# A change to a kernel

A Trainium2 kernel in Tile. Each change is traced through the code before it is run; then its result is given, and at the end why.

## The inputs

From the reference program:

~~~python
D_MODEL = 2048
BATCH = 1
SEQ = 256
DEPTH = 2
N_META = 16
EPS = 1e-6
ATT_HEADS = 8
QK_NOPE = 128
QK_ROPE = 64
V_DIM = 128
Q_LORA = 512
KV_LORA = 256
ROPE_THETA = 10000.0
Q_BLOCK = 128
ATT_WIDTH = ATT_HEADS * V_DIM
SSM_GROUP = 16
SSM_WIDTH = D_MODEL - ATT_WIDTH
SSM_GROUPS = SSM_WIDTH // SSM_GROUP
SSM_STATE = 64
DT_MIN = 1e-3
DT_MAX = 1e-1
MIX_WIDTH = ATT_WIDTH + SSM_WIDTH
IN_COLS = Q_LORA + KV_LORA + QK_ROPE + SSM_WIDTH
D_FF = 5632
N_EXPERTS = 8
TOP_K = 2
D_FF_EXPERT = 1408
N_DENSE = (DEPTH + 1) // 2
N_MOE = DEPTH // 2
kernel_name = "hybrid_mla_s5_moe_encoder"
F32 = jnp.float32
~~~

The reference program's inputs, by name, type and shape:

~~~text
x: float32 [1, 256, 2048]
meta_tokens: float32 [16, 2048]
mix_norm: float32 [2, 2048]
w_in: float32 [2, 2048, 1856]
q_norm: float32 [2, 512]
w_uq: float32 [2, 512, 1536]
kv_norm: float32 [2, 256]
w_ukv: float32 [2, 256, 2048]
ssm_lambda_re: float32 [2, 2, 64, 64]
ssm_lambda_im: float32 [2, 2, 64, 64]
ssm_log_step: float32 [2, 2, 64]
ssm_b_re: float32 [2, 2, 64, 64, 16]
ssm_b_im: float32 [2, 2, 64, 64, 16]
ssm_c_re: float32 [2, 2, 64, 16, 64]
ssm_c_im: float32 [2, 2, 64, 16, 64]
ssm_d: float32 [2, 1024]
ssm_w_glu: float32 [2, 1024, 1024]
attn_out_norm: float32 [2, 1024]
ssm_out_norm: float32 [2, 1024]
w_out: float32 [2, 2048, 2048]
ffn_norm: float32 [2, 2048]
dense_w_gate: float32 [1, 2048, 5632]
dense_w_up: float32 [1, 2048, 5632]
dense_w_down: float32 [1, 5632, 2048]
moe_router: float32 [1, 2048, 8]
moe_w_gate: float32 [1, 8, 2048, 1408]
moe_w_up: float32 [1, 8, 2048, 1408]
moe_w_down: float32 [1, 8, 1408, 2048]
final_norm: float32 [2048]
~~~

## The kernel

This version passes the check below. Parts that the changes do not touch are left out, as marked.

~~~python
import math
from contextlib import ExitStack
import numpy as np
import concourse.bass as bass
import concourse.tile as tile
from concourse import mybir
F32 = mybir.dt.float32
F32R = mybir.dt.float32r
I32 = mybir.dt.int32
AF = mybir.ActivationFunctionType
OP = mybir.AluOpType
AX = mybir.AxisListType
D, L, NMETA = 2048, 272, 16
KD = D // 128
# ... lines 15 to 18 left out
NE, FE, FET = 8, 1408, 11
NG = 64
NC = 68
TC = 4
NQ = NG // 2
# ... lines 24 to 30 stand in the diff
PACEV, PACEW = 12000.0, 12000.0
AHEADF = 1
DEEP = 1
PTV = 2
LEAD = {"prep0": 800.0, "v0": 1200.0, "w0": 1350.0, "scan0": 1200.0,
        "prep1": 400.0, "v1": 800.0, "w1": 700.0, "scan1": 1200.0, "gate": 2125.0}
RAW_BUFS, SPL_BUFS = 5, 3
BLK = 1024
KTS = [(0, 128), (128, 128), (256, 16)]
QSCALE = 192.0 ** -0.5
MLOW, MTOK, MTRI, MIO = 0, 64, 72, 200
# ... lines 42 to 47 left out
GN = {"mix": 0, "ffn": 16, "q": 32, "kv": 36, "att": 38, "ssm": 46}
# ... lines 49 to 54 left out
class Arena:
# ... lines 56 to 58 left out
    def get(self, shape, p=128, top=False):
        w = int(np.prod(shape))
        w2 = (w + 15) // 16 * 16
        gaps, at = [], 0
        for a, b in sorted(self.live) + [(self.n, self.n)]:
            if a - at >= w2:
                gaps.append((at, a))
            at = max(at, b)
        assert gaps, ("arena full", shape, self.n, sorted(self.live))
        at = gaps[-1][1] - w2 if top else gaps[0][0]
        self.live.append((at, at + w2))
        self.peak = max(self.peak, sum(b - a for a, b in self.live))
        v = self.t[:p, at:at + w]
        if len(shape) > 1:
            names = " ".join(f"d{i}" for i in range(len(shape)))
            v = v.rearrange(f"p ({names}) -> p {names}", **{f"d{i}": s for i, s in enumerate(shape)})
        return Held(self, (at, at + w2), v)
    def room(self, *ws):
        live = list(self.live)
        for w in ws:
# ... lines 79 to 86 left out
            live.append((at, at + w))
        return True
class Held:
# ... lines 90 to 93 left out
    def free(self):
        self.arena.live.remove(self.span)
class Top:
    def __init__(self, arena):
        self.a = arena
    def get(self, shape, p=128):
        return self.a.get(shape, p, top=True)
class Ring:
    def __init__(self, arena, n, shape, p=128):
# ... lines 103 to 108 left out
    def free(self):
        for h in self.h:
            h.free()
class Stream:
    def __init__(self, nc, s, blocks, raw, wh, wl):
        self.nc, self.s, self.b, self.wh, self.wl = nc, s, blocks, wh, wl
        self.raw, self.room, self.buf = raw, [(t, len(blocks)) for t in raw], {}
# ... lines 116 to 118 left out
        self.old, self.turn, self.quiet = None, 0, False
    def ring(self, lo, i):
        if i < self.turn:
            r = self.old[lo]
            return r[i % len(r)][:, :self.b[i][1]]
        r = (self.wh, self.wl)[lo]
        return r[(i - self.turn) % len(r)][:, :self.b[i][1]]
    def deeper(self, wh, wl):
        assert self.old is None
        n = self.turn = self.nh
        self.old = self.wh, self.wl
        self.wh, self.wl = ([x] + [r[(n + j) % len(r)] for j in range(len(r))]
                            for x, r in ((wh, self.wh), (wl, self.wl)))
# ... lines 132 to 135 left out
    def place(self):
        while self.nr < self.nd and (self.cur - self.hold > self.nr if self.b[self.nr][2] else self.nl > self.nr):
            self.room.append(self.buf.pop(self.nr))
# ... lines 139 to 147 left out
    def high(self):
        i = self.nh
        if not self.b[i][2]:
            self.nc.scalar.activation(self.ring(0, i), self.src(i), AF.Copy)
        self.nh += 1
    def low(self):
        i = self.nl
        if not self.b[i][2]:
            self.nc.vector.tensor_tensor(self.ring(1, i), self.src(i),
                                         self.ring(0, i).bitcast(F32), op=OP.subtract)
        self.nl += 1
    def start(self):
        for _ in self.raw:
            self.load()
    def tend(self):
        m, n = self.s.m, len(self.b)
        now = self.s.now() + (-1e9 if self.quiet else self.slack)
        if self.nl < self.nh and (self.b[self.nl][2] or m.ready(self.ring(0, self.nl)) <= now + 300):
            self.low()
        if self.nh < min(n, self.nd, self.cur + len(self.wh) - self.hold):
            if self.b[self.nh][2] or (m.clear(self.ring(0, self.nh)) <= now
                                      and m.ready(self.src(self.nh)) <= now):
                self.high()
        while self.nd < n:
            p = self.place()
            if p is None or m.clear(p) > now + 500:
                break
            self.load()
    def take(self, n, hold=0):
        self.hold = hold
        if self.cur < 0 or self.off + n > self.b[self.cur][1]:
            assert self.cur < 0 or self.off == self.b[self.cur][1]
            self.cur += 1
            self.off = 0
            while self.nl <= self.cur:
                while self.nd <= self.cur:
                    self.load()
                if self.nh <= self.cur:
                    self.high()
                self.low()
        self.tend()
        i, a = self.cur, self.off
        self.off += n
        if self.b[i][2]:
# ... lines 192 to 200 stand in the diff
    def where(self, ap):
        tn = ap.tensor
        name = tn.name
        key = (name, ap.offset, tuple(tuple(x) for x in ap.ap))
        if key in self.units:
            return self.units[key]
        if name not in self.mem:
            if isinstance(tn, bass.DRamTensorHandle):
                self.mem[name] = None
            else:
                n = int(np.prod(tn.shape))
# ... lines 212 to 214 left out
        else:
            pat = [tuple(x) for x in ap.ap]
            n, off = self.mem[name][2], ap.offset
            sb = bass.MemoryType.DRAM not in str(ap.space)
            if sb:
                row = n // tn.shape[0]
# ... lines 221 to 229 left out
            for i, (st, c) in enumerate(pat):
                if st == 0 or c == 1:
                    continue
                if i == len(pat) - 1 and st == 1:
                    run = c
                    continue
# ... lines 236 to 239 left out
            if u[-1] - u[0] == len(u) - 1:
                u = slice(int(u[0]), int(u[-1]) + 1)
# ... lines 242 to 253 left out
    def run(self, eng, cost, ins, outs, name=""):
# ... lines 255 to 259 left out
        for ap in outs:
            n, u = self.where(ap)
            if u is not None:
                w, r, _ = self.mem[n]
                t = max(t, r[u].max())
                if eng != "PE":
                    t = max(t, w[u].max())
        if eng == "PE" and t:
# ... lines 268 to 284 left out
    def dma(self, q, out, *ins):
# ... lines 286 to 289 left out
        t = max(t, self.t["DGE"]) if q != "pool" else t
        e = t + (500.0 if q != "pool" else 600.0)
        self.q[q] = e
        if q != "pool":
            self.t["DGE"] = e
        d = max(self.t["DMA"], e + 650.0) + size_all(out) / 90.0
        self.t["DMA"] = d
        self.mark("DMA", d, ins, [out])
        if self.log is not None:
            self.log.append(("DMA", d - size_all(out) / 90.0, d, "dma"))
        return d + 960.0
def size_all(ap):
    n = 1
    for x in ap.shape:
        n *= x
    return n
def size(ap):
    n = 1
    for x in ap.shape[1:]:
        n *= x
    return n
class Eng:
    def __init__(self, eng, model, tag, cost):
        self.eng, self.m, self.tag, self.cost = eng, model, tag, cost
    def __getattr__(self, name):
        f = getattr(self.eng, name)
        if name == "dma_start":
            def d(out, in_):
                f(out, in_)
                return self.m.dma(self.tag, out, in_)
            return d
        if name == "indirect_dma_start":
            def x(**k):
                f(**k)
                self.m.dma(self.tag, k["out"], k["in_"], k["in_offset"].ap)
            return x
        if self.cost is None:
            return f
        def g(*a, **k):
            ops = [x for x in a if isinstance(x, bass.AP)]
            ins = ops[1:] + [x for n, x in k.items() if isinstance(x, bass.AP) and n != "accum_out"]
            outs = ops[:1] + ([k["accum_out"]] if "accum_out" in k else [])
            self.m.run(self.tag, self.cost(name, ops, k), ins, outs, name)
            return f(*a, **k)
        return g
def psum(ap):
    return bass.MemoryType.PSUM in str(ap.space)
def pe_cost(name, a, k):
    n = size(a[0])
# ... lines 339 to 342 left out
    return 2 * max(107.0, n / 1.2 + 2)
def dve_cost(name, a, k):
    n = size(a[0]) if name != "tensor_reduce" else size(a[1])
    f = 65.0 + (63.0 if any(psum(x) for x in a) else 0.0)
# ... lines 347 to 352 stand in the diff
        m = sched.m
        self.vector = Eng(nc.vector, m, "DVE", dve_cost)
        self.scalar = Eng(nc.scalar, m, "ACT", act_cost)
# ... lines 356 to 361 stand in the diff
    def __init__(self):
        self.m = Model()
        self.side = []
        self.lead = dict(LEAD)
        self.idle = 0
# ... lines 367 to 372 stand in the diff
            return w()
        return self.now() >= w
    def now(self):
        return self.m.t["PE"]
    def add(self, gen, urgent=None):
        self.side.append([gen, None, urgent])
# ... lines 379 to 385 left out
    def run(self, gen=None):
        main = [gen, None] if gen is not None else None
        while True:
# ... lines 389 to 396 left out
            for t in list(self.side):
                if t[2] and not t[2]():
                    continue
                while self.ready(t[1]):
# ... lines 401 to 412 left out
            if not did:
                self.m.t["PE"] += 100.0
# ... lines 415 to 418 left out
    def where(self, tasks):
        out = []
        for g, w in tasks:
            while getattr(g, "gi_yieldfrom", None) is not None:
                g = g.gi_yieldfrom
            out.append((g.__name__, g.gi_frame.f_lineno if g.gi_frame else None, w))
        return out
    def soon(self, margin=600.0):
        return max(self.m.t["DVE"], self.m.t["ACT"]) + margin
class Kern:
    def __init__(self, ctx, tc, A, out, dbg=None):
# ... lines 430 to 432 left out
        self.pp = ctx.enter_context(tc.tile_pool(name="persist", bufs=1))
        ps = ctx.enter_context(tc.tile_pool(name="psum", bufs=1, space=bass.MemoryType.PSUM))
# ... lines 435 to 439 left out
        self.escr = [dp.tile([NG, 16, 112], F32, name=f"escr{l}") for l in range(2)]
# ... lines 441 to 443 left out
        self.xtok = dp.tile([256, D], F32, name="xtok")
        self.h = self.pp.tile([128, KD, L], F32, name="h")
# ... lines 446 to 449 left out
        self.XH = self.pp.tile([128, KD, L], F32R, name="XH")
        self.XL = self.pp.tile([128, KD, L], F32R, name="XL")
        self.Wt = self.pp.tile([128, 1280], F32, name="Wp")
        self.Wp = self.Wt[:, :2 * (TC + 2) * NG].rearrange("p (r s g) -> p r s g", r=2, s=TC + 2)
        self.L8 = self.pp.tile([128, 2, 2, NG], F32, name="L8")
# ... lines 455 to 457 left out
        raw = [self.pp.tile([128, BLK], F32, name=f"raw{i}") for i in range(RAW_BUFS)]
        wh = [self.pp.tile([128, BLK], F32R, name=f"wh{i}") for i in range(SPL_BUFS)]
        wl = [self.pp.tile([128, BLK], F32R, name=f"wl{i}") for i in range(SPL_BUFS)]
        self.S = Stream(nc, self.s, self.blocks(), raw, wh, wl)
        self.pend = []
        self.nsq = self.nsum = 0
        self.acc = None
# ... lines 465 to 477 left out
    def grab(self):
        yield lambda: len(self.avail) > 0
        if self.patient:
            yield lambda: len(self.avail) > 0 and self.s.m.clear(self.avail[0]) <= self.s.now() + 200
        return self.avail.pop(0)
    def drop(self, bank):
        self.avail.append(bank)
# ... lines 485 to 492 left out
        return Arena(p.tile([128, n], dtype, name="fa" if dtype == F32 else "ra"), n)
    def arenas(self, ctx, f32, f32r):
        return self.arena(ctx, f32, F32), self.arena(ctx, f32r, F32R)
    def blocks(self):
# ... lines 497 to 503 stand in the diff
        def add(ap):
            for i in range(ap.shape[0]):
                out.append((ap[i], ap.shape[2], False))
        add(A["w_moe_g"][0, 8:16])
# ... lines 508 to 515 left out
    def rdy(self, *aps):
        return self.s.m.ready(*aps) + 200.0
# ... lines 518 to 525 left out
    def gemm(self, ps, kt, xh, xl, wait=None):
        nc = self.nc
        for k in range(kt):
            if wait:
                yield wait(k)
            self.flush_ready()
            if xl is None:
                nc.tensor.matmul(ps, self.S.take(128), xh(k), start=(k == 0), stop=(k == kt - 1))
                yield None
                continue
            wh, wl = self.S.take(128)
            nc.tensor.matmul(ps, wh, xh(k), start=(k == 0), stop=False)
            nc.tensor.matmul(ps, wh, xl(k), start=False, stop=False)
            nc.tensor.matmul(ps, wl, xh(k), start=False, stop=(k == kt - 1))
            yield None
    def sq_acc(self, ps, src, width, k, kt, acc=None):
        n = src.shape[-1]
        self.nsq += 1
        while self.pend and self.nsq - self.nsum > 2:
            self.pend.pop(0)[0]()
        if acc is not None:
            acc = acc[:, :n]
            if k == 0:
                self.flush()
        s = acc if acc is not None and k == 0 else self.sq.next()[:, :n]
        self.nc.scalar.activation(s, src, AF.Square, scale=float(width ** -0.5))
        def add():
            self.nsum += 1
            self.nc.tensor.matmul(ps[:, :n], self.ones, s, start=(k == 0), stop=(k == kt - 1))
        def total():
            self.nsum += 1
            self.nc.tensor.matmul(ps[:, :n], self.ones, acc, start=True, stop=True)
        def join():
            self.nsum += 1
            if k:
                self.nc.vector.tensor_tensor(acc, acc, s, op=OP.add)
            if k == kt - 1:
                self.nsq += 1
                self.later(total, acc)
        self.later(add if acc is None else join, s)
    def later(self, f, *aps):
        self.pend.append((f, aps))
    def flush(self, n=0):
        while len(self.pend) > n:
            self.pend.pop(0)[0]()
    def flush_ready(self):
        while self.pend and self.rdy(*self.pend[0][1]) <= self.s.now():
            self.pend.pop(0)[0]()
    def rstd(self, ps, n, dst):
        self.flush()
        self.nc.scalar.activation(dst, ps[:, :n], AF.Sqrt, bias=self.eps[:, 0:1])
        self.nc.vector.reciprocal(dst, dst)
    def summed(self):
        while self.nsum < self.nsq:
            want = self.nsq
            def done():
                self.flush_ready()
                return self.nsum >= want
# ... lines 584 to 591 left out
    def hilo(self, hi, lo, src, g, now=False):
        self.nc.scalar.activation(hi, src, AF.Copy, scale=g)
        def low():
            self.nc.vector.scalar_tensor_tensor(lo, src, g, hi.bitcast(F32), op0=OP.mult, op1=OP.subtract)
        if now:
            low()
        else:
            self.later(low, hi)
    def gain(self, l, name, k):
        c = l * GNL + GN[name] + k
        return self.gn[:, c:c + 1]
    def feed_on(self, l, name, ks, c0, ps):
        for k in ks:
            src = self.h[:, k, c0:]
            hi, lo = self.XH[:, k, c0:], self.XL[:, k, c0:]
            g = self.gain(l, name, k)
            yield lambda: self.nsq - self.nsum < 3
            self.nc.scalar.activation(hi, src, AF.Copy, scale=g)
            self.sq_acc(ps, src, D, k, KD, self.acc)
            yield self.s.m.ready(hi)
            self.nc.vector.scalar_tensor_tensor(lo, src, g, hi.bitcast(F32), op0=OP.mult, op1=OP.subtract)
            self.fed = k + 1
    def feed(self, l, name, k, c0, ps):
        src = self.h[:, k, c0:]
        self.hilo(self.XH[:, k, c0:], self.XL[:, k, c0:], src, self.gain(l, name, k))
        self.sq_acc(ps, src, D, k, KD, self.acc)
    def start(self):
        nc, A = self.nc, self.A
        self.eye = self.cst[:, CE:CE + 16]
        nc.gpsimd.dma_start(self.cst, A["cst"])
        nc.vector.memset(self.ones, 1.0)
        nc.vector.memset(self.eps[:, 0:1], EPS)
        nc.vector.memset(self.eps[:, 1:2], math.pi / 2)
        nc.gpsimd.memset(self.Wt, 0.0)
        nc.scalar.dma_start(self.gn, A["gn"])
        nc.scalar.activation(self.tmp.next()[:, :1], self.eps[:, 0:1], AF.Sin)
        for a, b, n in ((0, 2, 1), (2, 4, 0), (4, 8, 1), (8, 12, 1), (12, 16, 2)):
            nc.scalar.dma_start(self.h[:, a:b], A["hT"][:, a:b])
            for _ in range(n):
                self.S.load()
    def exp_(self, l, F, x, shape, need_m1):
        nc = self.nc
        n, r, a, p = (F.get(shape, 64) for _ in range(4))
# ... lines 635 to 637 left out
        nc.vector.tensor_scalar(n.ap, n.ap, mag, None, op0=OP.subtract)
# ... lines 639 to 646 left out
        e = F.get(shape, 64)
        nc.vector.scalar_tensor_tensor(e.ap, a.ap, 1.0, p.ap, op0=OP.add, op1=OP.mult)
        m = None
        if need_m1:
            m = F.get(shape, 64)
            nc.vector.tensor_tensor(m.ap, a.ap, p.ap, op=OP.mult)
            nc.vector.scalar_tensor_tensor(m.ap, p.ap, -1.0, m.ap, op0=OP.add, op1=OP.add)
        for t in (n, r, a, p):
            t.free()
        return e, m
    def prep(self, l, F):
        nc, A = self.nc, self.A
        TT, V = nc.vector.tensor_tensor, nc.vector
        F = Top(F)
# ... lines 661 to 665 left out
        dt, _ = yield from self.exp_(l, F, par[:, 256:258], [2], False)
# ... lines 667 to 671 left out
        TT(v2(a.ap), v2(lre), dtb, op=OP.mult)
        TT(v2(th.ap), v2(lim), dtb, op=OP.mult)
# ... lines 674 to 677 left out
        V.tensor_scalar(k.ap, k.ap, mag, None, op0=OP.subtract)
# ... lines 679 to 689 left out
        nc.scalar.activation(sh.ap, th.ap, AF.Sin, scale=0.5)
        nc.scalar.activation(cs.ap, k.ap, AF.Sin, scale=-1.0, bias=self.eps[:64, 1:2])
        yield f"prep{l}"
        P = F.get([2, TC + 1, 2, 128], 64)
# ... lines 694 to 696 left out
        TT(t1.ap, em1.ap, cs.ap, op=OP.mult)
        TT(t2.ap, sh.ap, sh.ap, op=OP.mult)
        V.scalar_tensor_tensor(dr.ap, t2.ap, -2.0, t1.ap, op0=OP.mult, op1=OP.add)
        TT(li, e.ap, sn.ap, op=OP.mult)
# ... lines 701 to 704 left out
        TT(t1.ap, lre, lre, op=OP.mult)
        TT(t2.ap, lim, lim, op=OP.mult)
        TT(den.ap, t1.ap, t2.ap, op=OP.add)
# ... lines 708 to 710 left out
        TT(t1.ap, dr.ap, lre, op=OP.mult)
        TT(t2.ap, li, lim, op=OP.mult)
        TT(t1.ap, t1.ap, t2.ap, op=OP.add)
        TT(br.ap, t1.ap, den.ap, op=OP.mult)
        TT(t1.ap, li, lre, op=OP.mult)
        TT(t2.ap, dr.ap, lim, op=OP.mult)
        TT(t1.ap, t1.ap, t2.ap, op=OP.subtract)
        TT(bi.ap, t1.ap, den.ap, op=OP.mult)
# ... lines 719 to 806 left out
        TT = self.nc.vector.tensor_tensor
        yield self.rdy(pb, bt)
        yield f"v{l}"
        TT(v, pb, bt, op=OP.mult)
# ... lines 811 to 836 left out
        st = self.st
# ... lines 838 to 843 left out
        st = self.st
# ... lines 845 to 856 left out
    def ssm_x(self, l, F):
        nc, st = self.nc, self.st
# ... lines 859 to 870 left out
        for qb in range(4):
# ... lines 872 to 874 left out
            for q in range(0, 8, VG):
# ... lines 876 to 878 left out
                for i in range(VG):
# ... lines 880 to 888 left out
                    nc.scalar.activation(X[0:64, :, :, g::NQ].rearrange("p s r h -> p r h s"),
                                         ps[0:64, :, :, 0:NC - 1], AF.Copy)
                    nc.scalar.activation(X[64:128, ::-1, :, g::NQ].rearrange("p s r h -> p r h s"),
                                         ps[64:128, :, :, 1:NC], AF.Copy)
# ... lines 893 to 895 left out
    def ssm_scan(self, l, F):
        nc, st = self.nc, self.st
        TT = nc.vector.tensor_tensor
# ... lines 899 to 901 left out
        t1, t2 = F.get([2, NG], top=True), F.get([2, NG], top=True)
# ... lines 903 to 908 left out
        t1.free()
        t2.free()
        st["tX"] = self.rdy(X.ap)
        self.flags.add(("scan", l))
    def ssm_h(self, l, F):
        nc, st = self.nc, self.st
# ... lines 915 to 922 left out
        for T in TORD:
            for a in (0, 4):
# ... lines 925 to 928 left out
                nc.scalar.activation(t[0:64, :, :, 1:NC],
                                     X[0:64, :, :, g:g + 4].rearrange("p s r g -> p g r s"), AF.Copy)
                nc.vector.tensor_copy(t[64:128, :, :, 0:NC - 1],
                                      X[64:128, ::-1, :, g:g + 4].rearrange("p s r g -> p g r s"))
                st["hq"].append((t, self.rdy(t)))
# ... lines 934 to 940 stand in the diff
        ns = (2 * 2 * G * S * 16, 2 * 256, 2 * G * 128, 2 * G * S * 16, G * S * 16, NG, G * 16)
        n = sum((x + 15) // 16 * 16 for x in ns)
        yield lambda: F.room(n)
        own = F.get([n], top=True)
# ... lines 945 to 948 left out
        d2, Dd = f.get([NG], 16), f.get([G, 16], 16)
# ... lines 950 to 952 left out
        def load(g0, n, ring, name):
            t = ring.next()
            w = t.shape[2] * t.shape[3]
# ... lines 956 to 962 left out
        def toep(b, w):
# ... lines 964 to 974 left out
            nc.scalar.activation(e, ps, AF.Copy)
            self.drop(bank)
            yield self.rdy(e)
            g0 = first(b)
# ... lines 979 to 987 stand in the diff
                                  e[0:16, :, 0:TC].rearrange("p g s c -> p g (s c)"))
                nc.sync.dma_start(rows(self.escr[l], off, [[112, 16], [16 * 112, G], [1, x]]),
                                  e[32:48, :, 2:S - 1].rearrange("p g s c -> p g (s c)"))
                kept["e"] += 1
# ... lines 992 to 994 left out
        def spread(T):
            hf, qb = divmod(T, 4)
            for j in range(TC):
                nc.sync.dma_start(rows(self.mscr[l], (qb * 128 + 64 * hf + j) * 512, [[TC * 512, 16], [64, 8], [1, 64]]),
# ... lines 999 to 1001 left out
        for b in range(NB):
            if pace:
                yield self.s.now() + pace
# ... lines 1005 to 1009 left out
            w = rw.next()
            yield self.s.m.clear(w)
            def p(r):
                return (self.Wp[:, r, :, g0:g0 + G].rearrange("p s (g o) -> p s g o", o=1)
# ... lines 1014 to 1030 stand in the diff
                dst = self.wscr[l][T].rearrange("p (a r m) -> p a r m", a=8 // G, r=2)
                nc.sync.dma_start(dst[:, g0 % 8 // G], w[:, :, 1:TC + 1].rearrange("p r s g c -> p r (s g c)"))
                kept["w"] += 1
                if (g0 + G) % 8 == 0:
                    self.tW[l].add(T)
# ... lines 1036 to 1040 left out
            if (b + 1) * G % 8 == 0 and (b + 1) * G // 8 + 1 < NG // 8:
# ... lines 1042 to 1046 left out
        own.free()
    def ssm_w(self, l, F):
        st = self.st
# ... lines 1050 to 1053 left out
        rw, rm = Ring(F, 3, [8 // GW[l], 2, TC, GW[l], 16]), Ring(F, 2, [8, 16 * TC])
# ... lines 1055 to 1067 left out
    def ssm_y(self, l, F):
        nc, st = self.nc, self.st
        q0 = NMETA if l else 0
        N, k0 = L - q0, q0 // TC
        yield self.has("scan", l)
        yield lambda: "rh" in st and self.R is not None and F.room(8 * N, 512, 512) and self.R.room(8 * N, 8 * N)
        R = self.R
        g_ = st["g"] = F.get([8, N], top=True)
        gh, gl = st["gh"], st["gl"] = R.get([8, N]), R.get([8, N])
        ry = Ring(F, 2, [TC, 8, 16], NC)
        idn = self.cst[:NC, CI:CI + NC]
        def turn(T, y, t):
            yield t
            bank = yield from self.grab()
            ps = bank[:, :L].rearrange("p (t k) -> p t k", t=TC)
            for j in range(TC):
                nc.tensor.transpose(ps[:, j], y[:, j].rearrange("p g c -> p (g c)"), idn)
            nc.scalar.activation(g_[:, T].rearrange("p (k t) -> p t k", t=TC), ps[:, :, k0:], AF.Gelu_apprx_tanh)
            self.drop(bank)
            nc.scalar.activation(gh[:, T], g_[:, T], AF.Copy)
            yield self.rdy(gh[:, T])
            nc.vector.tensor_tensor(gl[:, T], g_[:, T], gh[:, T].bitcast(F32), op=OP.subtract)
            st["nT"] += 1
        st["nT"] = 0
        for i, T in enumerate(TORD):
# ... lines 1093 to 1098 left out
            ps = bank[:NC].rearrange("p (g t c) -> p g t c", g=8, t=TC)
# ... lines 1100 to 1117 left out
        for r in (ry, st["rh"], st["U"], st["X"]) + st["rw"]:
            r.free()
        self.flags.add(("Y", l))
    def ahead(self, l, F):
        yield from self.prep(l, F)
        def put_v(b, v):
            n = VG * 256
            a = b * n % 1024
            def put():
                self.nc.sync.dma_start(self.vscr[b * n // 1024][:, a:a + n], v.rearrange("p g r m -> p (g r m)"))
                kept.append(b)
            self.post(put, v)
        kept = []
        def pace(b):
            return self.s.now() + PACEV * VG / 4, lambda: len(kept) >= b
# ... lines 1133 to 1138 left out
        ps = bank[:, :n]
# ... lines 1140 to 1145 left out
    def latent(self, l, ps, n, src, hi, lo, name, kt, r):
# ... lines 1147 to 1153 left out
        if hi is None:
            for m in range(kt):
                V.scalar_tensor_tensor(src[:, m], src[:, m], self.gain(l, name, m), r, op0=OP.mult, op1=OP.mult)
# ... lines 1157 to 1161 left out
        for m in range(kt):
            self.nc.scalar.activation(hi[:, m, :n], src[:, m], AF.Copy, scale=self.gain(l, name, m))
        for m in range(kt):
            yield self.rdy(hi[:, m, :n])
            V.scalar_tensor_tensor(lo[:, m, :n], src[:, m], self.gain(l, name, m), hi[:, m, :n].bitcast(F32),
                                   op0=OP.mult, op1=OP.subtract)
        self.st["t" + name] = self.rdy(lo[:, :, :n])
        self.flags.add((name, l))
    def mixer(self, l, F, R, swap=None):
        nc = self.nc
        TT = nc.vector.tensor_tensor
        q0 = NMETA if l else 0
        N = L - q0
        XH, XL = self.XH, self.XL
        raw = l == 0
        E = R if raw else F
        self.R = None if raw else R
        st = self.st = {"sc": 0, "nu": 0}
        add = self.s.add
        add(self.attention(l, F, N, q0))
        add(self.ssm_x(l, F), (lambda: st["sc"] >= XHEAD) if l else None)
        add(self.ssm_scan(l, F))
        add(self.ssm_h(l, F))
        add(self.ssm_y(l, F))
        add(self.ssm_w(l, F))
# ... lines 1187 to 1205 stand in the diff
            self.flags.add(("u", l, T))
        rin_r = r_in.ap.rearrange("p (k j) -> p j k", j=TC)[:, ::-1]
        pre = []
# ... lines 1209 to 1221 stand in the diff
                ps = pre.pop(0)
            else:
                ps = self.psum("m")[:, :L]
                yield from self.gemm(ps, KD, *x)
            yield self.has("r_in", l)
            yield lambda: st["nu"] >= i - 1
            ue = rue.next()
            TT(ue, ps.rearrange("p (k j) -> p j k", j=TC)[:, ::-1], rin_r, op=OP.mult)
            self.post(lambda: put_u(T, ue), ue)
        for i, T in enumerate(TORD):
            yield from u_tile(i, T)
        if raw:
            cqh, cql, ckh, ckl = cqf, None, ckf, None
# ... lines 1235 to 1239 left out
        cq, ck = pair(cqh, cql), pair(ckh, ckl, slice(0, L))
        def ap(t):
            return None if t is None or raw else t.ap
        nq = self.psum("n")
        for m in range(4):
            ps = self.psum("m")[:, :N]
            yield from self.gemm(ps, KD, *xq)
            if m == 0:
                rue.free()
            TT(cqf[:, m], ps, r_in[:, q0:], op=OP.mult)
            self.sq_acc(nq, cqf[:, m], 512, m, 4, acc)
        rq, rk = F.get([N]), F.get([L])
        add(self.latent(l, nq, N, cqf.ap, ap(cqh), ap(cql), "q", 4, rq.ap))
        nk = self.psum("n")
        for m in range(2):
            ps = self.psum("m")[:, :L]
# ... lines 1256 to 1272 stand in the diff
        vv, v3 = E.get([2, 1024]), E.get([2, 128])
        nq = 2 if raw else 1 + DEEP
        rqn, rkn = Ring(F, nq, [N]), Ring(F, nq, [L])
        st["kpe"], st["qr"], st["vv"], st["v3"] = kpe, qr, vv, v3
        st["rings"] = Ring(E, 6 if raw else 2 + 2 * DEEP, [L]), Ring(F, 2, [3, N]), Ring(E, 8, [4])
# ... lines 1278 to 1284 left out
        for m in range(4):
            ps = self.psum("m")[:, :N]
            yield from self.gemm(ps, 4, *cq)
            yield lambda: m < 2 or m - 2 in st["rope"]
            t = rqr.next()
            nc.scalar.activation(t, ps, AF.Copy)
            add(self.rope(qr[:, m], t, q0, N, lambda m=m: roped(m)))
        yield st["tkv"]
        w = [self.S.take(1024, k) for k in range(2)]
        for i, (a, n) in enumerate(KTS):
            for c in range(2):
                ps = self.psum("m")
                for k in range(2):
                    if raw:
# ... lines 1299 to 1301 left out
                        continue
                    wh, wl = w[k][0][:, c * 512:c * 512 + 512], w[k][1][:, c * 512:c * 512 + 512]
                    nc.tensor.matmul(ps, ckh[:, k, a:a + 128], wh, start=(k == 0), stop=False)
                    nc.tensor.matmul(ps, ckl[:, k, a:a + 128], wh, start=False, stop=False)
                    nc.tensor.matmul(ps, ckh[:, k, a:a + 128], wl, start=False, stop=(k == 1))
                    yield None
                if i < 2:
                    nc.scalar.activation(vv[:, i, c * 512:c * 512 + 512], ps, AF.Copy)
                    continue
                for j in range(4):
                    nc.scalar.activation(v3[32 * j:32 * j + n, c], ps[:n, j * 128:j * 128 + 128], AF.Copy)
        for h in range(HEADS):
            yield lambda: h - st["sc"] < nq
            q, k = rqn.next(), rkn.next()
            ps = self.psum("m")[:, :N]
            yield from self.gemm(ps, 4, *cq)
            nc.scalar.activation(q, ps, AF.Copy)
            ps = self.psum("m")[:, :L]
            yield from self.gemm(ps, 2, *ck)
            nc.scalar.activation(k, ps, AF.Copy)
            st["qk"][h] = q, k, self.rdy(q, k)
        yield self.has("att", l)
        for t in (cqh, ckh) + (() if raw else (cql, ckl)) + (kr, kpe, qr, vv, v3, rqn, rkn, rqr):
            t.free()
# ... lines 1326 to 1329 left out
        yield from self.w_out(l, 0, q0, ra.ap, None, ("ra", l))
        ra.free()
        yield self.has("Y", l)
        self.dump("ath", XH[:, :8])
        self.dump("atl", XL[:, :8])
# ... lines 1335 to 1341 stand in the diff
            t = self.tmp.next()[:, :N]
            nc.scalar.activation(t, ps, AF.Sigmoid)
# ... lines 1344 to 1350 stand in the diff
        yield from self.w_all(0, F, GW[0], 0)
    def mixer_end(self, l, F):
        q0 = NMETA if l else 0
        rs = F.get([L - q0])
        self.s.add(self.norm(self.ns, L - q0, rs.ap, ("rs", l)))
        self.nps = self.psum("n")
        yield from self.w_out(l, 1, q0, rs.ap, self.nps, ("rs", l))
        rs.free()
    def w_out(self, l, half, q0, r, nps, flag):
        nc = self.nc
        XH, XL = self.XH, self.XL
        N = L - q0
        for m in range(KD):
            self.S.quiet = half and l and m == KD - 1
            ps = self.psum("m")[:, :N]
            yield from self.gemm(ps, 8, lambda k: XH[:, 8 * half + k, q0:], lambda k: XL[:, 8 * half + k, q0:])
# ... lines 1367 to 1369 left out
            hm = self.h[:, m, q0:]
            nc.vector.tensor_tensor(hm, hm, t, op=OP.add)
            if half and l:
                self.route_feed(m, nps)
            elif half and m < 8:
                self.feed(l, "ffn", m, q0, nps)
        if half and not l:
            self.fed = 8
            self.s.add(self.feed_on(l, "ffn", range(8, KD), q0, nps))
    def attention(self, l, F, N, q0):
        nc, st = self.nc, self.st
# ... lines 1381 to 1389 left out
        def scores(h):
# ... lines 1391 to 1394 left out
            for a, m in qts:
# ... lines 1396 to 1403 left out
                nc.scalar.activation(p, ps, AF.Exp, scale=QSCALE, bias=c[:, 1:2], accum_out=c[:, 2:3])
# ... lines 1405 to 1408 left out
        def tail(h, a, p, c):
# ... lines 1410 to 1412 left out
            nc.scalar.activation(p, p, AF.Copy, scale=c[:, 3:4])
            P[h, a] = p
        def turn(h):
# ... lines 1416 to 1461 left out
    def dense(self, F, R):
        nc = self.nc
        TT = nc.vector.tensor_tensor
        XH, XL, h = self.XH, self.XL, self.h
# ... lines 1466 to 1512 left out
        self.acc = None
# ... lines 1514 to 1534 left out
    def route_feed(self, m, nps):
# ... lines 1536 to 1541 left out
        nc.scalar.activation(s, src, AF.Square, scale=float(D ** -0.5))
# ... lines 1543 to 1546 left out
        def turn():
# ... lines 1548 to 1555 left out
        def add():
            self.nsum += 1
            for i in range(2):
                nc.tensor.matmul(nps[:, i:i + 1], s[:, i * 128:(i + 1) * 128], self.ones[:, 0:1],
                                 start=(m == 0 and i == 0), stop=(m == KD - 1), skip_group_check=True)
        self.later(turn, src)
        self.later(add, s)
    def turned(self, m):
        nc, z = self.nc, self.z
        if m % 2:
# ... lines 1566 to 1572 left out
            def scale():
# ... lines 1574 to 1580 left out
    def route(self, F):
        nc, z = self.nc, self.z
        V, TT = nc.vector, nc.vector.tensor_tensor
# ... lines 1584 to 1591 left out
        low = k[:, MLOW:MLOW + 64].rearrange("p (i e f) -> p i e f", i=1, e=8).to_broadcast([128, 2, 8, 8])
        TT(t, a, b, op=OP.is_equal)
        TT(f, a, b, op=OP.is_gt)
        TT(t, t, low, op=OP.mult)
        TT(t, t, f, op=OP.add)
# ... lines 1597 to 1600 left out
        ps = self.psum("m")
# ... lines 1602 to 1608 left out
        V, TT = nc.vector, nc.vector.tensor_tensor
# ... lines 1610 to 1627 left out
        TT(f.ap, f.ap, rc.ap, op=OP.mult)
# ... lines 1629 to 1643 left out
        TT(t.ap, t.ap, lg.ap, op=OP.add)
# ... lines 1645 to 1652 left out
    def onehot(self, e, base):
        z = self.z
        io, rk = z["k"][:, MIO:MIO + 128], z["rank2" if base else "rank"]
# ... lines 1656 to 1667 left out
        ps = yield from self.grab()
# ... lines 1669 to 1680 left out
        ps = yield from self.grab()
# ... lines 1682 to 1694 left out
        self.nc.vector.tensor_tensor(lo, ps, hi.bitcast(F32), op=OP.subtract)
# ... lines 1696 to 1700 left out
        for _ in range(3):
# ... lines 1702 to 1743 left out
    def gate_up(self, S, e, c):
# ... lines 1745 to 1748 left out
        for n, kk in enumerate(HALVES if c + e == 0 else range(KD)):
# ... lines 1750 to 1753 left out
            for ps in (pg, pu):
                wh, wl = S.take(w)
# ... lines 1756 to 1766 left out
        nc.scalar.activation(sg, pg, AF.Silu, scale=z["sc"][:, e, 0:1])
# ... lines 1768 to 1772 left out
        def turn():
# ... lines 1774 to 1788 left out
    def down(self, S, e):
# ... lines 1790 to 1793 left out
        for q in range(4):
            ps = self.psum("s")
            for f in range(FET):
                wh, wl = S.take(512)
# ... lines 1798 to 1825 left out
    def experts(self, S, F, base, then=None):
# ... lines 1827 to 1848 left out
        nc, tc, z, S = self.nc, self.tc, self.z, self.S
# ... lines 1850 to 1862 left out
        S.slack, S.quiet = SLACK, False
# ... lines 1864 to 1883 left out
    def all(self, stop=None):
# ... lines 1885 to 1899 left out
        with ExitStack() as c1:
            F, R = self.arenas(c1, FA_DENSE, RA_DENSE)
# ... lines 1902 to 1909 left out
        with ExitStack() as c1:
            F, R = self.arenas(c1, FA_MIX, RA_MIX)
            run(self.mixer(1, F, R))
            run()
        with ExitStack() as c1:
            F, R = self.arenas(c1, FA_MOE, RA_MOE)
            c3 = c1.enter_context(ExitStack())
            T = self.arena(c3, RH_MOE, F32)
# ... lines 1918 to 2051 left out
~~~

## The check

Each version is built for the chip and then run in the instruction-level simulator with its race detector on. The run must end, and the outputs must be finite and agree with the reference within bounds. A version can fail by a data race, a semaphore race, a deadlock, NaN or inf, wrong values, a read of memory that it has not written, or a refusal by the build. The simulator fills memory that was never written with NaN and refuses most reads of bytes that still belong to an earlier tile. Tile gives a tile its slot at its first write; tiles of one tag take their slots in the order in which the code first writes them, while other ready work may be reordered; a deadlock over slots is found when the kernel is built.

## Change 1, to the kernel above

~~~diff
--- before.py
+++ after.py
@@ -24,7 +24,7 @@
 VG = 2
 TORD = (0, 4, 1, 5, 2, 6, 3, 7)
 SLACK = 6000.0
-NRAW = 40
+RAW = (30, 40)
 VQ = 3
 GW = (2, 4)
 XHEAD = 0
@@ -192,9 +192,9 @@
             return self.src(i)[:, a:a + n]
         return self.ring(0, i)[:, a:a + n], self.ring(1, i)[:, a:a + n]
 class Model:
-    OUT = {"PE": 197.0, "DVE": 127.0, "ACT": 152.0, "DMA": 960.0}
+    OUT = {"PE": 197.0, "DVE": 127.0, "ACT": 152.0, "POOL": 200.0, "DMA": 960.0}
     def __init__(self):
-        self.t = {"PE": 0.0, "DVE": 0.0, "ACT": 0.0, "DGE": 0.0, "DMA": 0.0}
+        self.t = {"PE": 0.0, "DVE": 0.0, "ACT": 0.0, "POOL": 0.0, "DGE": 0.0, "DMA": 0.0}
         self.q = {}
         self.mem, self.units = {}, {}
         self.log = None
@@ -347,6 +347,8 @@
     return f + n * {"reciprocal": 6.4, "memset": 0.3, "tensor_scalar": 0.6}.get(name, 1.05)
 def act_cost(name, a, k):
     return (52.0 if psum(a[1]) else 93.0) + (93.0 if "accum_out" in k else 0.0) + 0.84 * size(a[0])
+def pool_cost(name, a, k):
+    return 250.0 + 2.2 * size(a[0])
 class Proxy:
     def __init__(self, nc, sched):
         self._nc = nc
@@ -356,6 +358,7 @@
         self.tensor = Eng(nc.tensor, m, "PE", pe_cost)
         self.sync = Eng(nc.sync, m, "SP", None)
         self.gpsimd = Eng(nc.gpsimd, m, "pool", None)
+        self.pool = Eng(nc.gpsimd, m, "POOL", pool_cost)
     def __getattr__(self, name):
         return getattr(self._nc, name)
 class Sched:
@@ -367,6 +370,8 @@
     def ready(self, w):
         if w is None:
             return True
+        if w == "pool":
+            return self.m.t["POOL"] < self.now() + 1500.0
         if isinstance(w, str):
             return self.m.t["DVE"] < self.now() + self.lead[w]
         if callable(w):
@@ -497,7 +502,7 @@
         out = []
         for n in ("w_mix0", "w_dense", "w_mix1"):
             ap = self.A[n]
-            out += [(ap[i], ap.shape[2], n == "w_mix0" and i < NRAW) for i in range(ap.shape[0])]
+            out += [(ap[i], ap.shape[2], n == "w_mix0" and RAW[0] <= i < RAW[1]) for i in range(ap.shape[0])]
         return out + self.moe_blocks()
     def moe_blocks(self):
         out, A = [], self.A
@@ -934,7 +939,9 @@
                 n += 1
     def w_all(self, l, F, G, pace):
         nc, A = self.nc, self.A
-        TT = nc.vector.tensor_tensor
+        TT = (nc.vector if l else nc.pool).tensor_tensor
+        VT = nc.vector.tensor_tensor
+        turn = "w1" if l else "pool"
         NB = NG // G
         S = TC + 2
         yield self.has("prep", l)
@@ -979,9 +986,9 @@
             dd = d2[:, g0:g0 + G].rearrange("p (g o) -> p g o", o=1).to_broadcast([16, G, 16])
             ey = self.eye[0:16].rearrange("p (o c) -> p o c", o=1).to_broadcast([16, G, 16])
             q = Dd.ap
-            TT(e[0:16, :, 0], e[0:16, :, 0], e[32:48, :, S - 1], op=OP.add)
-            TT(q, dd, ey, op=OP.mult)
-            TT(e[0:16, :, 0], e[0:16, :, 0], q, op=OP.add)
+            VT(e[0:16, :, 0], e[0:16, :, 0], e[32:48, :, S - 1], op=OP.add)
+            VT(q, dd, ey, op=OP.mult)
+            VT(e[0:16, :, 0], e[0:16, :, 0], q, op=OP.add)
             def store():
                 off, x = g0 * 16 * 112, 16 * (TC - 1)
                 nc.sync.dma_start(rows(self.escr[l], off + x, [[112, 16], [16 * 112, G], [1, 16 * TC]]),
@@ -1014,17 +1021,17 @@
                         .to_broadcast(sh))
             def cc(r):
                 return c[:, :, r, :].rearrange("p (o g) c -> p o g c", o=1).to_broadcast(sh)
-            yield f"w{l}"
+            yield turn
             TT(w[:, 0], p(0), cc(0), op=OP.mult)
-            yield f"w{l}"
+            yield turn
             TT(t.ap, p(1), cc(1), op=OP.mult)
-            yield f"w{l}"
+            yield turn
             TT(w[:, 0], w[:, 0], t.ap, op=OP.subtract)
-            yield f"w{l}"
+            yield turn
             TT(w[:, 1], p(0), cc(1), op=OP.mult)
-            yield f"w{l}"
+            yield turn
             TT(t.ap, p(1), cc(0), op=OP.mult)
-            yield f"w{l}"
+            yield turn
             nc.vector.scalar_tensor_tensor(w[:, 1], w[:, 1], -1.0, t.ap, op0=OP.mult, op1=OP.subtract)
             def put(g0=g0, w=w):
                 T = g0 // 8
@@ -1187,19 +1194,16 @@
         add(self.ssm_v1(l, F) if l else self.ssm_v0(l, F))
         if l == 0:
             add(self.w0(F))
-        st["accs"] = None if raw else [F.get([L]) for _ in range(2)]
+        st["accs"] = [E.get([L]) for _ in range(2)]
         cqf, ckf = F.get([4, N]), F.get([2, L])
-        st["acc"] = acc = None if raw else st["accs"][0].ap
+        acc = st["accs"][0].ap
+        st["acc"] = None if raw else acc
         r_in = F.get([L])
         st["X"], st["U"] = self.xu if raw else self.room_xu(F)
         rue = Ring(F, 2, [TC, NC])
         def pair(h, l, *s):
             return lambda k: h[(slice(None), k) + s], None if l is None else lambda k: l[(slice(None), k) + s]
-        if raw:
-            X0 = E.get([KD, L])
-            x, xq = pair(X0, None), pair(X0, None)
-        else:
-            x, xq = pair(XH, XL), pair(XH, XL, slice(q0, L))
+        x, xq = pair(XH, XL), pair(XH, XL, slice(q0, L))
         def put_u(T, ue):
             nc.gpsimd.dma_start(self.uscr[l][T], ue.rearrange("p j k -> p (j k)"))
             st["nu"] += 1
@@ -1209,13 +1213,20 @@
         if l == 0:
             self.nps = self.psum("n")
             pre = [self.psum("m")[:, :L] for _ in range(2)]
-            for k in range(KD):
-                nc.scalar.activation(X0[:, k], self.h[:, k], AF.Copy, scale=self.gain(0, "mix", k))
-                self.sq_acc(self.nps, self.h[:, k], D, k, KD)
-                self.flush_ready()
+            for k in range(KD + 1):
+                if k < KD:
+                    self.feed(0, "mix", k, 0, self.nps)
+                if k == 0:
+                    continue
+                self.flush(2)
                 for ps in pre:
-                    nc.tensor.matmul(ps, self.S.take(128), X0[:, k], start=(k == 0), stop=(k == KD - 1))
+                    wh, wl = self.S.take(128)
+                    nc.tensor.matmul(ps, wh, XH[:, k - 1], start=(k == 1), stop=False)
+                    nc.tensor.matmul(ps, wh, XL[:, k - 1], start=False, stop=False)
+                    nc.tensor.matmul(ps, wl, XH[:, k - 1], start=False, stop=(k == KD))
                 yield None
+            while self.pend[0][0].__name__ != "add":
+                self.flush(len(self.pend) - 1)
         add(self.norm(self.nps, L, r_in.ap, ("r_in", l)))
         def u_tile(i, T):
             if pre:
@@ -1256,17 +1267,15 @@
             yield from self.gemm(ps, KD, *x)
             TT(ckf[:, m], ps, r_in.ap, op=OP.mult)
             yield self.has("root", "q", l)
-            self.sq_acc(nk, ckf[:, m], 256, m, 2, None if raw else st["accs"][1].ap)
+            self.sq_acc(nk, ckf[:, m], 256, m, 2, st["accs"][1].ap)
         add(self.latent(l, nk, L, ckf.ap, ap(ckh), ap(ckl), "kv", 2, rk.ap))
         ps = self.psum("m")[:, :L]
         yield from self.gemm(ps, KD, *x)
-        if raw:
-            X0.free()
         kr = E.get([L], top=True)
         TT(kr.ap, ps, r_in.ap, op=OP.mult)
         yield self.has("q", l)
         yield self.has("kv", l)
-        for t in (rq, rk, r_in) + (() if raw else (cqf, ckf)):
+        for t in (rq, rk, r_in) + (tuple(st["accs"]) if raw else (cqf, ckf)):
             t.free()
         yield lambda: F.room(0 if raw else 2304, 4 * N, *[3 * N] * 2, *[L] * (7 if raw else 7 + 4 * DEEP), *[16] * (0 if raw else 8))
         kpe, qr = F.get([L]), F.get([4, N])
@@ -1335,7 +1344,7 @@
         self.dump("g", st["g"].ap)
         g, gh, gl = st["g"], st["gh"], st["gl"]
         ns = self.ns = self.psum("n")
-        acc = None if raw else self.Wt[:, BLK:]
+        acc = self.Wt[:, 2 * (TC + 2) * NG:][:, :L] if raw else self.Wt[:, BLK:]
         for m in range(8):
             ps = self.psum("m")[:, :N]
             yield from self.gemm(ps, 8, lambda k: gh[:, k], lambda k: gl[:, k])
@@ -1344,7 +1353,7 @@
             TT(t, t, g[:, m], op=OP.mult)
             self.hilo(XH[:, 8 + m, q0:], XL[:, 8 + m, q0:], t, self.gain(l, "ssm", m))
             self.sq_acc(ns, t, 1024, m, 8, acc)
-        for t in [g, gh, gl] + (st["accs"] or []):
+        for t in [g, gh, gl] + ([] if raw else st["accs"]):
             t.free()
     def w0(self, F):
         yield self.has("V0", 0)
~~~

### Trace

1. The diff, hunk by hunk.
- `NRAW = 40` becomes `RAW = (30, 40)`, so `w_mix0` blocks 0..29 become split blocks and 30..39 stay raw.
- `Model` gains a "POOL" clock. `pool_cost`, the proxy member `nc.pool` and the wait word "pool" are added.
- `w_all`: for l = 0 the products on the `w` ring, `t`, `Wp` and `c` move to GpSimd. The `e` and `Dd` work stays on VectorE as `VT`.
- `mixer`: `accs` comes from `E` for both layers. `X0` disappears, and layer 0 reads `XH`/`XL`.
- The first two u tiles: a loop over `range(KD + 1)` with `feed`, `flush(2)`, three matmuls per bank, and a closing `while` on `self.pend`.
- The `nk` sums now use `accs[1]`, and raw frees `accs` with `rq, rk, r_in`.
- The layer-0 gate accumulator is `self.Wt[:, 768:1040]`.

2. Block kinds against takes. The x GEMMs cover 8 u tiles, 4 q tiles, 2 kv tiles and 1 rope tile: 15 tiles × 16 k × 128 columns = 30720 columns, or 30 blocks of 1024. The low-rank GEMMs take 4·4·128 + 2·1024 + 8·(4 + 2)·128 = 2048 + 2048 + 6144 = 10240 columns, or 10 blocks. Blocks 0..29 therefore return pairs, matching `wh, wl = self.S.take(128)` and `gemm` with a non-None `xl`. Blocks 30..39 return a single slice, matching `cql = None`. The first loop takes 2 × 16 = 32 slices, or 4 blocks, as before. The tuple shapes agree.

3. The GpSimd products. `w`, `t`, `Wp` and `c` are arena or persistent SBUF tiles. The Trainium skill bars GpSimd from PSUM, and the printed pool operands include no PSUM. The last combine stays `nc.vector.scalar_tensor_tensor`. The cross-engine waits are generated from tile accesses, so pool writes precede that read. In `Sched.ready` the test `w == "pool"` comes before the lookup `self.lead[w]`, so no key is missing. `OUT` and `t` both hold "POOL". This closes.

4. The first loop: does every `XL[:, k-1]` exist when the matmul reads it? `feed` calls `hilo` without `now`, so the ScalarE copy into `XH[:, k]` is issued at once, while the VectorE write of `XL[:, k]` is only queued by `self.later(low, hi)`. `sq_acc` then queues `add`, provided `self.acc` is the None that the constructor sets. Each feed therefore appends [low, add], two entries.

5. Trips by hand.
- k = 0: the list is [low0, add0], then `continue`.
- k = 1: `nsq` is 2 and `nsum` is 0, so the `> 2` loop pops nothing. The list is [low0, add0, low1, add1]. `self.flush(2)` runs low0 and add0. The matmuls read `XH[:, 0]` and `XL[:, 0]`, both written.
- k = 8: the list on entry is [low7, add7], and feed 8 makes four entries. `flush(2)` runs low7 and add7, and the matmuls read index 7. Good.
- k = 15: feed 15 makes [low14, add14, low15, add15]. `flush(2)` runs the 14 pair, and the matmuls read index 14. [low15, add15] remains.

6. The last trip, k = 16. `if k < KD` is false, so nothing is added and the list holds exactly two entries. `flush` is `while len(self.pend) > n`, with 2 > 2 false, so low15 is not run. The next lines issue `nc.tensor.matmul(ps, wh, XL[:, k - 1], ...)` with k - 1 = 15 for both banks. Only after the loop does `while self.pend[0][0].__name__ != "add": self.flush(len(self.pend) - 1)` pop low15, which is the first write of `XL[:, 15]`.

7. Could something else run low15 in the `yield None` between k = 15 and k = 16? The removed loop called `self.flush_ready()`; the new one does not. The printed callers of a flush are `gemm`, `summed`, `rstd` and `sq_acc` with an accumulator. The `norm` task that closes these sums is added after the loop, and the main generator's own `gemm` calls follow it. `take` and `tend` load and split weights but do not touch `pend`. The bodies of `post` and parts of the layer-0 side tasks are left out, so a flush there is not visible. No printed line provides one.

8. Has anything earlier filled `XL[:, 15]`? `XL` is a persistent tile. The printed `start` sets `ones`, `eps` and `Wt`, not `XL`. The old layer-0 path used `X0` and reached `XH`/`XL` only later. Lines of `all` before the mixer are left out, but the visible lines show no writer. Tile dependencies follow issue order, so a later write cannot feed an earlier read; it is merely ordered after that read. The matmul therefore consumes 128 × 272 elements that have never been written, which the simulator holds as NaN.

9. The accumulators. For layer 0, `accs` is obtained from `E = R` before use. `X0` held 16·272 = 4352 words against two accumulators of 272, so the arena demand falls. The raw list frees both after the "q" and "kv" flags, and the final loop uses `[] if raw`, so there is no double free. Whether the dtype of `R` matches `ones` stands in lines left out.

10. The gate accumulator. `2 * (TC + 2) * NG` = 768, and 768 + 272 = 1040 ≤ 1280, so it lies outside `Wp` and inside `Wt`. The first `sq_acc` at k = 0 writes it before any `join` reads it.

11. Weighing. The block kinds, pool work and accumulators close on the printed lines. The last trip of the prologue does not: the low half of k-tile 15 is read by both u banks before its only visible first write. This follows from issue order on every schedule, with no race needed. The forecast is a read of unwritten memory, whose NaN would otherwise spread through the u tiles.

Verdict before the run: it reads memory that it has not written, or goes out of bounds (chance of passing: 12 in 100).

### Result

The version read memory that it had not written, or went out of bounds.

~~~text
RuntimeError: Attempt to read data for sbuf tensor XL_91 (id: 12) accessed memory that's uninitialized
~~~

## Trying a fix

Step 6 found this fault. `XL_91` is the persistent tile `XL`, and the uninitialized part is `XL[:, 15]`. The last trip must issue low15 before its matmuls. Flushing to one entry does that; the closing `while` then has no `low` left to find and goes.

~~~diff
--- before.py
+++ after.py
@@ -1219,5 +1219,5 @@
                 if k == 0:
                     continue
-                self.flush(2)
+                self.flush(2 if k < KD else 1)
                 for ps in pre:
                     wh, wl = self.S.take(128)
@@ -1226,6 +1226,4 @@
                     nc.tensor.matmul(ps, wl, XH[:, k - 1], start=False, stop=(k == KD))
                 yield None
-            while self.pend[0][0].__name__ != "add":
-                self.flush(len(self.pend) - 1)
         add(self.norm(self.nps, L, r_in.ap, ("r_in", l)))
         def u_tile(i, T):
~~~

At k = 16 the queue ends in low15, add15, so `flush(1)` issues low15 and the matmuls then read a written `XL[:, 15]`. add15 stays for the norm task, or is issued early if another entry stands behind it; both orders keep the sum. The remaining risk is a second fault, hidden so far, in the GpSimd products or the new accumulators. Chance of passing: 85 in 100.

The patched version passed the check.

The run confirms that issuing low15 before the last matmuls cures the fault; the patched version was not run on a chip. It keeps the split blocks, the GpSimd products and the new accumulators. What it gives up is small: add15 may be issued earlier if another entry stands behind it. Dropping the closing `while` was not tested alone, so it is not proven that this line was needed or harmful.

## Why change 1 failed

The rule comes from the check: an SBUF read by a matmul, as here, needs an earlier write, and a write that still waits in a queue of closures is no write yet. Before the change the matmuls into the two u banks took their moving operand only from `X0[:, k]`, which `nc.scalar.activation` wrote directly in the same trip, so no queued entry stood between the write and the matmul.

A chip would be harmed too: by the code, two u tiles would sum stale SBUF bytes (not run).

The trace in hindsight. Step 6 decided it. The recounts hold: 15 tiles × 2048 columns are 30 blocks; 2048 + 2048 + 6144 = 10240 columns are 10 blocks; 768 + 272 = 1040 fits in 1280. Step 3 took `c` and `t` as SBUF tiles though their creation is left out, and step 7 could not see every side task or `post`. The message settles that no earlier flush or write filled the bytes of XL that were read. The dtype doubt of step 9 drew no refusal from the build, and the patched version ran to the end with these accumulators and with outputs within bounds. The trace named no second fault, and the run of the patched version showed none.

To carry over. Where a loop gains an extra drain trip that consumes the previous index, and a producer's write is deferred in a queue, count the queue on the trip that feeds nothing: a flush to a fixed length can leave the last write unissued.
